# A change to a kernel

A Trainium2 kernel in raw Bass. Each change is traced through the code before it is run; then its result is given, and at the end why.

## The inputs

From the reference program:

~~~python
D_MODEL = 1024
BATCH = 1
SEQ = 1024
DEPTH = 1
DEC_BATCH = 8
DEC_SEQ = 8
PAST_LEN = 8192
PAGE_SIZE = 128
CONV_K = 3
CONV_CH = D_MODEL // 2
GLA_HEADS = 4
GLA_DK = D_MODEL // 8
GLA_DV = D_MODEL // 4
GLA_QK = GLA_HEADS * GLA_DK
GLA_V = GLA_HEADS * GLA_DV
GLA_LOWRANK = 16
GLA_TAU = 16.0
GLA_CHUNK = 64
CM_GROUPS = 4
CM_CHUNK = 128
CM_GCH = D_MODEL // 8
CM_CH = CM_GROUPS * CM_GCH
SPLIT_SIZES = (CONV_CH, CONV_CH, CONV_CH,
               GLA_QK, GLA_QK, GLA_V, GLA_V, GLA_LOWRANK,
               CM_CH, CM_CH,
               D_MODEL, D_MODEL, D_MODEL)
D_IN = sum(SPLIT_SIZES)
MOE_GROUPS = 8
EXPERTS_PER_GROUP = 8
N_EXPERTS = MOE_GROUPS * EXPERTS_PER_GROUP
TOP_K = 2
D_EXPERT = D_MODEL // 4
MOE_BLOCK = 128
EPS = 1e-6
kernel_name = 'hybrid_conv_gla_chunkmlp_hiermoe_step'
~~~

The reference program's inputs, by name, type and shape:

~~~text
x_prompt: float32 [1, 1024, 1024]
x_sample: float32 [8, 8, 1024]
state_conv: float32 [1, 8, 2, 512]
state_gla: float32 [1, 8, 4, 128, 256]
norm1_g: float32 [1, 1024]
w_in: float32 [1, 1024, 8720]
conv_w: float32 [1, 3, 512]
gla_a2: float32 [1, 16, 512]
gla_a_b: float32 [1, 512]
gla_norm_g: float32 [1, 256]
cm_norm_g: float32 [1, 4, 128]
cm_ws: float32 [1, 4, 128, 128]
cm_b: float32 [1, 4, 128]
proj_a: float32 [1, 512, 1024]
proj_b: float32 [1, 1024, 1024]
proj_c: float32 [1, 512, 1024]
w_out: float32 [1, 1024, 1024]
norm2_g: float32 [1, 1024]
router_group_w: float32 [1, 1024, 8]
router_group_b: float32 [1, 8]
router_expert_w: float32 [1, 1024, 64]
router_expert_b: float32 [1, 64]
exp_w1: float32 [1, 64, 1024, 256]
exp_w3: float32 [1, 64, 1024, 256]
exp_w2: float32 [1, 64, 256, 1024]
final_norm_g: float32 [1024]
~~~

## The kernel

This version passes the check below. Parts that the changes do not touch are left out, as marked.

~~~python
import concourse.bass as bass
from concourse import mybir
from contextlib import ExitStack
F32 = mybir.dt.float32
F32R = mybir.dt.float32r
I32 = mybir.dt.int32
ALU = mybir.AluOpType
ACT = mybir.ActivationFunctionType
AX = mybir.AxisListType
P = 128
D = 1024
KD = D // P
# ... lines 13 to 15 left out
NTOK = SEQ + NDEC
# ... lines 17 to 20 left out
HEADS, DK, DV = 4, 128, 256
CHUNK = 64
# ... lines 23 to 26 left out
NE = GROUPS * EPG
DE = 256
# ... lines 29 to 34 left out
NPAD = NT * P
BR = 64
NSLOT = 2 * NTOK
NOVF = (NSLOT - 1) // BR
NBLK = NE + NOVF
# ... lines 40 to 45 stand in the diff
          gla_norm_g, cm_norm_g, cm_ws, cm_b, proj_a, proj_b, proj_c, w_out, norm2_g,
          rg_w, rg_b, re_w, re_b, exp_w1, exp_w3, exp_w2, final_g,
          y_prompt, y_sample, conv_p, gla_p, conv_s, gla_s, chunk_v):
    def dram(name, shape, dt=F32):
        return nc.dram_tensor(name, shape, dt, kind="Internal").ap()
# ... lines 51 to 53 left out
    mixT = dram("mixT", (D, NTOK))
    x2d = dram("x2d", (NTOK, D))
    xn2d = dram("xn2d", (NTOK, D))
    table = dram("slot_table", (BR * NBLK, 1), I32)
    yb = dram("yb", (NBLK * BR, D))
# ... lines 59 to 62 left out
    with ctx:
        def sem(name):
            return ctx.enter_context(nc.semaphore(name))
        def sem2(name):
            return [sem(f"{name}{i}") for i in range(2)]
        def sbuf(stack):
            return lambda name, shape, dt=F32: stack.enter_context(nc.sbuf_tensor(name, shape, dt))
# ... lines 70 to 76 left out
        tidx = keep("tidx", [BR, NBLK], I32)
# ... lines 78 to 80 left out
        sb = sbuf(ph)
# ... lines 82 to 88 left out
        sb = sbuf(ph1)
# ... lines 90 to 99 left out
        sb = sbuf(ph1)
# ... lines 101 to 120 left out
        sb = sbuf(ph)
# ... lines 122 to 157 left out
        sb = sbuf(ph)
# ... lines 159 to 162 left out
        PL = [sb(f"PL{i}", [P, 16, P], F32R) for i in range(2)]
# ... lines 164 to 170 left out
        sb = sbuf(ph)
# ... lines 172 to 190 left out
        sb = sbuf(ph)
        gmx = sb("gmx", [P, NT, 1])
# ... lines 193 to 218 left out
        dsti = sb("dsti", [P, 2, NT], I32)
        ovx = sb("ovx", [1, NOVF, NE])
        iV = sb("iV", [1, NOVF, NE], I32)
        ioV = sb("ioV", [1, NOVF, NE])
        ovn = sb("ovn", [1, NOVF + 1])
# ... lines 224 to 246 stand in the diff
        slot = sb("slot", [P, NT], I32)
# ... lines 248 to 255 stand in the diff
        FY = [sb(f"FY{i}", [P, 2, D]) for i in range(2)]
        FS = [sb(f"FS{i}", [P, D]) for i in range(2)]
        FO = [sb(f"FO{i}", [P, D]) for i in range(2)]
        jf = sb("jf", [P, D])
        gt6 = [sb(f"gt6{i}", [P, 2]) for i in range(2)]
# ... lines 261 to 265 left out
        ps = ctx.enter_context(nc.psum_tensor("ps", [P, 8, 512], F32))
        s_bar = sem("phase_done")
        s_const = sem("constants_ready")
        s_alone = {e.engine: sem(f"alone_{n}") for n, e in
                   (("sp", nc.sync), ("pool", nc.gpsimd), ("dve", nc.vector), ("pe", nc.tensor))}
        def barrier(eng, k):
            eng.drain().then_inc(s_bar, 1)
            eng.wait_ge(s_bar, 5 * k)
        def wait_alone(eng, sem_, value):
            eng.wait_ge(sem_, value)
            eng.sem_inc(s_alone[eng.engine], 1)
        def wait_if_any(eng, sem_, value):
            if not (isinstance(value, int) and value <= 0):
                eng.wait_ge(sem_, value)
        def turn_of(st, j, buffers=2):
# ... lines 281 to 283 left out
        yz_ready, yz_st = sem("zeros_ready"), sem("zeros_stored")
        x_in, g1_in = sem2("x_in"), sem("norm1_gain_in")
        rms_ready, xn_ready, xt_done = sem("rms_ready"), sem("xn_ready"), sem("xn_transposed")
        xh_ready, xl_ready = sem("xh_ready"), sem("xl_ready")
        w_in_s = sem2("w_chunk_in")
        wh_ready, wl_ready, w_used = sem("wh_ready"), sem("wl_ready"), sem("w_used")
        t_mm, t_ev, t_st = sem("tok_product"), sem("tok_evacuated"), sem2("tok_stored")
        f_mm, f_ev, f_st = sem("feat_product"), sem("feat_evacuated"), sem2("feat_stored")
        a_in, a_mm = (sem(f"lowrank_{n}") for n in ("in", "product"))
        cv_in, cv_st, cv_z = sem("conv_in"), sem("conv_stored"), sem("conv_done")
        cm_in, cm_wd0, cm_w, cm_wt, cm_wc = (sem(f"mlp_{n}") for n in ("in", "zeroed_and_masked", "diag_in", "w_transposed", "w_copied"))
        cm_sq, cm_rt, cm_v, cm_mm, cm_z, cm_st, cm_u, cm_vc = (
            sem(f"mlp_{n}") for n in ("v_squares", "v_rms", "v_normed", "mixed", "done", "stored", "u_in", "v_copied"))
        g_in, g_din, g_pin, g_r = sem2("gla_in"), sem("gla_decay_in"), sem("gla_qk_in"), sem("gla_gain_in")
        g_c, g_a, g_zc, g_z, g_b, g_e, g_q = (
            sem(f"gla_{n}") for n in ("consts", "decay_product", "decay_copied", "decay_ln", "decay_sum", "decay_exp", "qk"))
        g_kp, g_kc, g_u, g_s = (sem(f"gla_{n}") for n in ("k_transposed", "k_copied", "update", "state"))
        g_ap, g_am, g_o = (sem(f"gla_{n}") for n in ("scores", "scores_masked", "out"))
        g_kz = sem("gla_k_masked")
        g_rg, g_rt, g_n, g_tp, g_tc = (sem(f"gla_{n}") for n in ("r_gain", "out_rms", "out_normed", "out_transposed", "done"))
        g_st, g_sv = sem2("gla_stored"), sem("gla_states_stored")
        z_in, z_hi, z_lo = [sem(f"z_in{i}") for i in range(NZ)], sem("z_hi"), sem("z_lo")
        p_in, p_hi, p_lo, p_mm, p_ev = (sem(f"proj_{n}") for n in ("in", "hi", "lo", "product", "gated"))
        sg_in, mix_ready, mix_st = sem("gate_in"), sem("mix_ready"), sem("mix_stored")
        wo_in, wo_hi, wo_lo, m_in, m_hi, m_lo = [sem(f"wo_in{i}") for i in range(4)], sem("wo_hi"), sem("wo_lo"), sem2("mix_in"), sem("mix_hi"), sem("mix_lo")
        r4_in, o_mm, x2_ready, x2_rms, n2_ready, n2_tp, n2_tc, l_mm, l_ready = (
            sem(n) for n in ("router_in", "out_product", "x2_ready", "x2_rms", "xn2_ready", "xn2_transposed", "xn2_copied", "logit_product", "logits_ready"))
# ... lines 311 to 321 stand in the diff
            def __init__(self, turn, slot):
                self.t, self.s, self.n = turn, slot, turn * 2 + slot
                self.static = isinstance(turn, int)
                self.first = self.static and turn == 0
            def ahead(self, d):
                return Step(self.t + (self.s + d) // 2, (self.s + d) % 2)
            def within(self, n):
                return not self.static or 0 <= self.n < n
        def steps(eng, body, n, ends=False):
            body(Step(0, 0))
            body(Step(0, 1))
            last = n // 2 - ends
            if last > 1:
                with eng.Fori(1, last) as t:
                    body(Step(t, 0))
                    body(Step(t, 1))
            if ends:
                body(Step(last, 0))
# ... lines 340 to 349 stand in the diff
        T_TURNS = [(C_V, 2), (C_R, 2), (C_VV, 1)]
        F_TURNS = [(C_H, 4), (C_K, 1), (C_U, 1), (C_G, 6)]
        NTC = 2 * sum(n for _, n in T_TURNS)
        NFC = 2 * sum(n for _, n in F_TURNS)
        F0 = NTC // 2
        GATES0 = F0 + 6
        def chunks(eng, all_turns, base, body, base0=None):
            base0 = base if base0 is None else base0
            for col, n in all_turns:
                lo = 0
                if base == base0 or n == 1:
                    for s in range(2):
                        body(col, Step(0, s), Step(base, s), Step(base - base0, s))
                    lo = 1
                if n > lo:
                    with eng.Fori(lo, n) as t:
                        for s in range(2):
                            body(col, Step(t, s), Step(t + base, s), Step(t + (base - base0), s))
                base += n
        def gate_chunks(eng, body, before, middle, after, n=6):
            def turn(t, work):
                if work:
                    before(t)
                body(C_G, Step(t, 0), Step(t + GATES0, 0), Step(t + (GATES0 - F0), 0))
                if work:
                    middle(t)
                body(C_G, Step(t, 1), Step(t + GATES0, 1), Step(t + (GATES0 - F0), 1))
                if work:
                    after(t)
# ... lines 379 to 395 left out
        def _(sp):
            sp.dma_start(g1b[:], norm1_g[0:1, :].to_broadcast([P, D])).then_inc(g1_in, 16)
# ... lines 398 to 402 left out
            def load_w(col, st, all_, here):
                if not all_.first:
                    sp.wait_ge(wl_ready, all_.n - 1)
                sp.dma_start(RAW[st.s][:], w_in_v[:, :, bass.ds(st.n * CW + col, CW)]).then_inc(w_in_s[st.s], 16)
# ... lines 407 to 426 left out
            def conv_load(c):
                for to, base in ((cH, C_H), (cG, C_CG), (cB, C_BG)):
                    sp.dma_start(to, feat[bass.ds(c * P + base, P), :]).then_inc(cv_in, 16)
                sp.dma_start(cwt[:], conv_w[0][:, bass.ds(c * P, P)].rearrange("k p -> p k")).then_inc(cv_in, 16)
                for b in range(2):
                    sp.dma_start(cps[:, :, b], state_conv[0][:, b, bass.ds(c * P, P)].rearrange("s p -> p s")).then_inc(cv_in, 16)
            def conv_store(c):
                sp.wait_ge(cv_z, c + 1)
                sp.dma_start(zT[bass.ds(c * P, P), :], cout).then_inc(cv_st, 16)
                sp.dma_start(conv_p[0, 0][:, bass.ds(c * P, P)].rearrange("k p -> p k"), cpp[:, SEQ:SEQ + 2]).then_inc(cv_st, 16)
# ... lines 437 to 439 left out
            def mlp_load(c):
                sp.dma_start(uT, feat[bass.ds(c * P + C_U, P), :]).then_inc(cm_u, 16)
            def mlp_store(c):
                sp.wait_ge(cm_z, c + 1)
                sp.dma_start(zT[bass.ds(c * P + 12 * P, P), :], zc[:]).then_inc(cm_st, 16)
# ... lines 445 to 468 left out
            def load_qk(st):
                h = st.n
                wait_if_any(sp, g_q, h * 2)
                sp.dma_start(a2h[:], gla_a2[0][:, bass.ds(h * P, P)]).then_inc(g_din, 16)
                sp.dma_start(abh[:], gla_a_b[0:1, bass.ds(h * P, P)].rearrange("a p -> p a")).then_inc(g_din, 16)
                sp.dma_start(qT[:], feat[bass.ds(h * P + C_Q, P), :]).then_inc(g_pin, 16)
                sp.dma_start(kT[:], feat[bass.ds(h * P + C_K, P), :]).then_inc(g_pin, 16)
            def load_head(st):
                h, s = st.n, st.s
                for to, base in ((vt[s], 0), (rt[s], 1024)):
                    sp.dma_start(to[:, 0:NFULL, :], tokd[0:SEQ, bass.ds(h * DV + base, DV)]
                                 .rearrange("(t p) c -> p t c", p=P)).then_inc(g_in[s], 16)
                    sp.dma_start(to[0:NDEC, NFULL, :], tokd[SEQ:NTOK, bass.ds(h * DV + base, DV)]).then_inc(g_in[s], 16)
                sp.dma_start(Sd[s][:], state_gla[0][:, bass.ds(h, 1)].rearrange("s a d e -> d (s a) e")).then_inc(g_in[s], 16)
# ... lines 483 to 487 left out
            def gla(st):
# ... lines 489 to 497 left out
                sp.dma_start(gla_p[0, 0][bass.ds(h, 1)].rearrange("a d e -> (a d) e"), S[:, NCHUNK, :]).then_inc(g_sv, 16)
                sp.dma_start(gla_s[0][:, bass.ds(h, 1)].rearrange("s a d e -> d (s a) e"), Sn[:]).then_inc(g_sv, 16)
# ... lines 500 to 506 left out
            def load_weights(st):
                if not (st.first and st.s == 0):
                    sp.wait_ge(p_lo, st.n)
                for k0, kn, w in ((0, 4, proj_a), (4, 8, proj_b), (12, 4, proj_c)):
                    sp.dma_start(PR[:, k0:k0 + kn, :], w[0].rearrange("(k p) c -> p k c", p=P)[:, :, bass.ds(st.n * P, P)]).then_inc(p_in, 16)
# ... lines 512 to 517 left out
            def load_proj(st):
                n = st.n
                again = not (st.first and st.s == 0)
                if again:
                    load_weights(st)
                    sp.wait_ge(mix_ready, n)
                    sp.dma_start(mixT[bass.ds((n - 1) * P, P), :], ymix[1 - st.s]).then_inc(mix_st, 16)
                for b in range(3):
                    sp.dma_start(sg[:, b, :], feat[bass.ds(n * P + C_G + b * D, P), :]).then_inc(sg_in, 16)
# ... lines 527 to 536 left out
            def load_r4():
                sp.dma_start(g2b[:], norm2_g[0:1, :].to_broadcast([P, D])).then_inc(r4_in, 16)
# ... lines 539 to 552 left out
                load_wo(i)
            load_m(Step(0, 1), P)
            load_r4()
            with sp.Fori(1, NFULL // 2) as t:
                load_m(Step(t, 0), P)
# ... lines 558 to 590 stand in the diff
                r0 = SEQ if rows < P else st.n * P
                sp.dma_start(FX[st.s][0:rows], x2d[bass.ds(r0, rows), :]).then_inc(c_in[st.s], 16)
            sp.dma_start(gfb[:], final_g.rearrange("(a n) -> a n", a=1).to_broadcast([P, D])).then_inc(c_g, 16)
            load_c(Step(0, 0), P)
            load_c(Step(0, 1), P)
            barrier(sp, 6)
            n_more = sp.value_load(eovf[0:1, NOVF:NOVF + 1], min_val=0, max_val=NOVF)
            with sp.If(n_more > 0):
# ... lines 599 to 605 stand in the diff
                load_c(Step(t, 1), P)
            load_c(Step(NFULL // 2, 0), NDEC)
            barrier(sp, 8)
        @block.gpsimd
        def _(pool):
# ... lines 611 to 617 left out
            def store_zeros(part):
                pool.wait_ge(yz_ready, 1)
                b0, n = NE + part * (NOVF // 3), NOVF // 3 if part < 2 else NOVF - 2 * (NOVF // 3)
                pool.dma_start(yb[b0 * BR:(b0 + n) * BR, :].rearrange("(b p) c -> p b c", p=BR),
                               yt[0:BR, 0:D].rearrange("p (a c) -> p a c", a=1).to_broadcast([BR, n, D])).then_inc(yz_st, 16)
            def store_t(col, st, all_, here):
                base = {C_V: 0, C_R: 1024, C_VV: 2048}[col]
                pool.wait_ge(t_ev, all_.n * NT + NT)
                cols = bass.ds(st.n * CW + base, CW)
# ... lines 627 to 629 left out
            def store_f(col, st, all_, here):
                pool.wait_ge(f_ev, here.n * 2 + 2)
                pool.dma_start(feat[bass.ds(st.n * CW + col, CW), :].rearrange("(a p) n -> p a n", p=P), OF[st.s][:]).then_inc(f_st[st.s], 16)
# ... lines 633 to 683 left out
            def r_gain(st):
                pool.wait_ge(g_in[st.s], st.t * 80 + 80)
                pool.tensor_tensor(rt[st.s][:], rt[st.s][:], rg[:].rearrange("p (a c) -> p a c", a=1).to_broadcast([P, NT, DV]),
                                   ALU.mult).then_inc(g_rg, 1)
# ... lines 688 to 712 left out
            def store_n2(st, rows):
                pool.wait_ge(n2_ready, st.n + 1)
                pool.dma_start(x2d[tok(st.n, rows), :], X2[st.s][0:rows]).then_inc(n2_st[st.s], 16)
                pool.dma_start(xn2d[tok(st.n, rows), :], N2[st.s][0:rows]).then_inc(n2_st[st.s], 16)
# ... lines 717 to 724 left out
            pool.memset(XG[0][:], 0.0)
            pool.memset(XG[1][:], 0.0)
# ... lines 727 to 729 left out
            for t in range(NT):
                for k in range(2):
                    pool.indirect_dma_start(out=table[:, :], out_offset=bass.IndirectOffsetOnAxis(ap=dsti[:, k, t:t + 1], axis=0),
                                            in_=slot[:, t:t + 1], in_offset=None,
                                            bounds_check=BR * NBLK - 1, oob_is_err=False).then_inc(r_sc, 16)
# ... lines 735 to 754 stand in the diff
                with pool.Fori(0, n_more) as j:
                    gather(More(j), lag=1)
            barrier(pool, 7)
            def gather_c(st, rows):
# ... lines 759 to 761 left out
                pool.tensor_copy(cix[s][:], yrow[:, :, bass.ds(n, 1)].rearrange("p k a -> p (k a)")).then_inc(c_ix, 1)
                wait_alone(pool, c_ix, n + 1)
                for k in range(2):
                    pool.indirect_dma_start(out=FY[s][0:rows, k, :], out_offset=None, in_=yb[:, :],
                                            in_offset=bass.IndirectOffsetOnAxis(ap=cix[s][0:rows, k:k + 1], axis=0),
                                            bounds_check=NBLK * BR - 1, oob_is_err=False).then_inc(cy_in[s], 16)
# ... lines 768 to 773 left out
            def move_c(st):
                gather_c(st.ahead(2), P)
                store_c(st, P)
            steps(pool, move_c, NFULL - 2)
# ... lines 778 to 785 left out
        def _(act):
            act.wait_ge(s_const, 1)
            def squares(n):
# ... lines 789 to 792 left out
                act.activation(rtt[s][0:rows], ssq[s][0:rows], ACT.Sqrt, bias=epsc[0:rows], scale=1.0 / D).then_inc(rms_ready, 1)
            def x_high(n):
                s, rows = n % 2, rows_of(n)
                act.wait_ge(xt_done, n + 1)
                act.activation(XH[:, :, tok(n, rows)], xpos(s)[:, :, 0:rows], ACT.Copy).then_inc(xh_ready, 1)
            def split_w(all_):
# ... lines 799 to 802 left out
                act.activation(WH[s][:], RAW[s][:], ACT.Copy).then_inc(wh_ready, 1)
# ... lines 804 to 847 left out
            act.activation(wsT[:], ps[:, 6, :].rearrange("p (g t) -> p g t", g=NCH), ACT.Copy).then_inc(cm_wc, 1)
            act.activation(wsdT[:], ps[0:NDEC, 7, 0:NCH * NDEC].rearrange("p (g t) -> p g t", g=NCH), ACT.Copy).then_inc(cm_wc, 1)
# ... lines 850 to 856 left out
            act.activation(smz[:], ps[:, 6, 0:NCH * NDEC].rearrange("p (g t) -> p g t", g=NCH), ACT.Copy).then_inc(cm_wc, 1)
# ... lines 858 to 864 left out
            act.activation(WH[0][:, :, 0:P], RAW[0][:, :, 0:P], ACT.Copy).then_inc(wh_ready, 1)
# ... lines 866 to 892 left out
            def k_copy(st, j):
                rows, b = rows_of(j), turn_of(st, j, 3)
                act.wait_ge(g_kp, st.n * NT + (j + 1))
                act.activation(ket[b][0:rows], ps[0:rows, 3, 0:P], ACT.Copy).then_inc(g_kc, 1)
# ... lines 897 to 903 left out
            def out_copy(st, j):
# ... lines 905 to 908 left out
                act.activation(zb[st.s][:, :, j * P:j * P + rows], ps[:, 4, 0:DV].rearrange("p (a t) -> p a t", a=2)[:, :, 0:rows],
                               ACT.Copy).then_inc(g_tc, 1)
# ... lines 911 to 916 left out
            def gla(st):
                nxt = st.ahead(1)
                more = nxt.within(HEADS)
# ... lines 920 to 934 left out
            def hi_z(n):
                act.wait_ge(z_in[n % NZ], n // NZ * 16 + 16)
                act.activation(ZH[:, n, :], zr[n % NZ], ACT.Copy).then_inc(z_hi, 1)
            def hi_p(st):
# ... lines 939 to 941 left out
                act.activation(PH[st.s][:], PR[:], ACT.Copy).then_inc(p_hi, 1)
# ... lines 943 to 950 left out
            def hi_wo(i):
                act.wait_ge(wo_in[i], 16)
                act.activation(WOH[:, 2 * i:2 * i + 2, :], WOR[:, 2 * i:2 * i + 2, :], ACT.Copy).then_inc(wo_hi, 1)
            def hi_m(st, rows):
# ... lines 955 to 957 left out
                act.activation(MH[st.s][:, :, 0:rows], MR[st.s][:, :, 0:rows], ACT.Copy).then_inc(m_hi, 1)
            def norm2(st, rows, meanwhile):
# ... lines 960 to 962 left out
                act.activation(rt4[0:rows], ss4[0:rows], ACT.Sqrt, bias=epsc[0:rows], scale=1.0 / D).then_inc(x2_rms, 1)
# ... lines 964 to 967 left out
                act.activation(NTt[:, :, 0:rows], ps[:, 4:6, :].rearrange("p b (k t) -> p (b k) t", k=4)[:, :, 0:rows], ACT.Copy).then_inc(n2_tc, 1)
# ... lines 969 to 973 left out
            steps(act, lambda st: norm2(st, P, lambda: hi_m(st.ahead(2), P)), NFULL - 2)
            norm2(Step(NFULL // 2 - 1, 0), P, lambda: hi_m(Step(NFULL // 2, 0), NDEC))
            norm2(Step(NFULL // 2 - 1, 1), P, lambda: None)
            norm2(Step(NFULL // 2, 0), NDEC, lambda: None)
            barrier(act, 4)
            act.wait_ge(r_df, 1)
# ... lines 980 to 1053 stand in the diff
                act.activation(jf[0:rows], FS[st.s][0:rows], ACT.Square, accum_out=ss6[0:rows])
                act.drain()
                act.activation(rt6[0:rows], ss6[0:rows], ACT.Sqrt, bias=epsc[0:rows], scale=1.0 / D).then_inc(c_rms, 1)
            token_tiles(act, norm_f)
            barrier(act, 8)
        @block.vector
        def _(dve):
# ... lines 1061 to 1063 left out
            def normalise(n):
# ... lines 1065 to 1070 left out
                dve.scalar_tensor_tensor(out=XN[s][0:rows], in0=X[s][0:rows], scalar=rst[s][0:rows], in1=g1b[0:rows],
                                         op0=ALU.mult, op1=ALU.mult).then_inc(xn_ready, 1)
            def x_low(n):
                s, rows = n % 2, rows_of(n)
                dve.wait_ge(xh_ready, n + 1)
                dve.tensor_tensor(XL[:, :, tok(n, rows)], xpos(s)[:, :, 0:rows], XH[:, :, tok(n, rows)].bitcast(F32),
                                  ALU.subtract).then_inc(xl_ready, 1)
            def low_w(col, st, all_, here):
                dve.wait_ge(wh_ready, all_.n + 1)
                dve.tensor_tensor(WL[st.s][:], RAW[st.s][:], WH[st.s][:].bitcast(F32), ALU.subtract).then_inc(wl_ready, 1)
# ... lines 1081 to 1098 left out
            dve.tensor_tensor(vvt[:], vvt[:], cmg[:].rearrange("p (a c) -> p a c", a=1).to_broadcast([P, NT, CONV_CH]), ALU.mult).then_inc(cm_v, 1)
            chunks(dve, F_TURNS[2:3], F0 + 5, low_w, F0)
            def conv(c):
# ... lines 1102 to 1114 left out
                dve.tensor_tensor(cout, cB, cout, ALU.mult).then_inc(cv_z, 1)
            def mlp(c):
# ... lines 1117 to 1126 left out
                dve.tensor_tensor(zc[:], zc[:], uT, ALU.mult).then_inc(cm_z, 1)
            def conv_and_copy(c):
# ... lines 1129 to 1135 left out
                dve.tensor_copy(zc[:, 0:SEQ].rearrange("p (n t) -> p n t", t=P), vvt[:, 0:NFULL, bass.ds(c * P, P)]).then_inc(cm_vc, 1)
            gate_chunks(dve, low_w, nothing, conv_and_copy, mlp)
            dve.wait_ge(wh_ready, NTC + NFC + 1)
            dve.tensor_tensor(WL[0][:, :, 0:P], RAW[0][:, :, 0:P], WH[0][:, :, 0:P].bitcast(F32), ALU.subtract).then_inc(wl_ready, 1)
# ... lines 1140 to 1170 left out
            def state(st, c):
# ... lines 1172 to 1175 left out
                dve.scalar_tensor_tensor(out=S[:, c + 1, :], in0=S[:, c, :], scalar=eb[st.s][:, last:last + 1], in1=ps[:, 5 + c % 2, 0:DV],
                                         op0=ALU.mult, op1=ALU.add).then_inc(g_s, 1)
# ... lines 1178 to 1183 left out
            def state_d(st, q):
                dve.wait_ge(g_u, st.n * per + (NCHUNK + q + 1))
                last = SEQ + q * DEC_T + DEC_T - 1
                dve.scalar_tensor_tensor(out=Sn[:, q, :], in0=Sd[st.s][:, q, :], scalar=eb[st.s][:, last:last + 1], in1=ps[:, 5 + q % 2, 0:DV],
                                         op0=ALU.mult, op1=ALU.add).then_inc(g_s, 1)
# ... lines 1189 to 1201 left out
            def gla(st):
                nxt = st.ahead(1)
                more = nxt.within(HEADS)
# ... lines 1205 to 1270 left out
            def resid(st, rows, meanwhile):
# ... lines 1272 to 1279 left out
                dve.scalar_tensor_tensor(out=N2[s][0:rows], in0=X2[s][0:rows], scalar=rs4[0:rows], in1=g2b[0:rows], op0=ALU.mult, op1=ALU.mult).then_inc(n2_ready, 1)
# ... lines 1281 to 1283 left out
            def logit_bias(st, rows):
                n = st.n
                dve.wait_ge(l_mm, n + 1)
                dve.tensor_tensor(lgt[0:rows, bass.ds(n, 1), :].rearrange("p a c -> p (a c)"), ps[0:rows, 6, 0:GROUPS + NE], rb[0:rows], ALU.add).then_inc(l_ready, 1)
# ... lines 1288 to 1307 left out
            dve.tensor_tensor(gva[:], lg, gmx[:].to_broadcast(wide), ALU.subtract).then_inc(r_df, 1)
# ... lines 1309 to 1322 left out
            dve.tensor_tensor(gd[:], v12[1][:], v12[0][:], ALU.subtract).then_inc(r_df, 1)
# ... lines 1324 to 1374 left out
            dve.scalar_tensor_tensor(out=rank[:], in0=hib[:], scalar=-float(BR), in1=rank[:], op0=ALU.mult, op1=ALU.add)
# ... lines 1376 to 1378 left out
            dve.scalar_tensor_tensor(out=cum[:], in0=tE[:], scalar=float(BR), in1=rank[:], op0=ALU.mult, op1=ALU.add)
            dve.scalar_tensor_tensor(out=hib[:], in0=rank[:], scalar=float(NBLK), in1=tE[:], op0=ALU.mult, op1=ALU.add)
            dve.drain()
            for k in range(2):
                for rows, to in ((cum, dsty), (hib, dst)):
                    dve.tensor_tensor(tE[:], oh[k][:], rows[:], ALU.mult)
# ... lines 1385 to 1394 left out
            dve.tensor_tensor(ovx[:], ove[0:1, :].rearrange("p (a e) -> p a e", a=1).to_broadcast([1, NOVF, NE]), ioV[:], ALU.is_le)
            dve.drain()
            dve.tensor_reduce(ovn[:, 0:NOVF], ovx[:], AX.X, ALU.add)
            dve.tensor_copy(ovn[:, NOVF:NOVF + 1], ove[0:1, NE - 1:NE])
            dve.drain()
# ... lines 1400 to 1457 stand in the diff
                n, s = st.n, st.s
                dve.wait_ge(c_in[s], st.t * 16 + 16)
                dve.wait_ge(cy_in[s], st.t * 32 + 32)
                dve.tensor_copy(gt6[s][:], gates[:, bass.ds(n, 1), :].rearrange("p a k -> p (a k)"))
                dve.drain()
                if not st.first:
                    dve.wait_ge(c_out, n - 1)
                dve.scalar_tensor_tensor(out=FS[s][0:rows], in0=FY[s][0:rows, 0, :], scalar=gt6[s][0:rows, 0:1], in1=FX[s][0:rows], op0=ALU.mult, op1=ALU.add)
                dve.drain()
                dve.scalar_tensor_tensor(out=FS[s][0:rows], in0=FY[s][0:rows, 1, :], scalar=gt6[s][0:rows, 1:2], in1=FS[s][0:rows], op0=ALU.mult, op1=ALU.add)
# ... lines 1468 to 1473 left out
                dve.scalar_tensor_tensor(out=FO[s][0:rows], in0=FS[s][0:rows], scalar=rs6[0:rows], in1=gfb[0:rows], op0=ALU.mult, op1=ALU.mult).then_inc(c_out, 1)
# ... lines 1475 to 1477 left out
        def _(pe):
# ... lines 1479 to 1485 left out
            def three(out, hi, lo, mhi, mlo, start, stop):
                pe.matmul(out, hi, mhi, start=start, stop=False)
                pe.matmul(out, hi, mlo, start=False, stop=False)
                return pe.matmul(out, lo, mhi, start=False, stop=stop)
# ... lines 1490 to 1572 left out
            def update(st, j):
                b = turn_of(st, j, 3)
                pe.wait_ge(g_kc, st.n * NT + (j + 1))
                for c in (2 * j, 2 * j + 1):
                    lo = (c % 2) * CHUNK
                    wait_if_any(pe, g_s, st.n * per + (c - 1))
                    pe.matmul(ps[:, 5 + c % 2, 0:DV], ket[b][lo:lo + CHUNK, :], vt[st.s][lo:lo + CHUNK, j, :], start=True, stop=True).then_inc(g_u, 1)
# ... lines 1580 to 1607 left out
            def gla(st):
                nxt = st.ahead(1)
                more = nxt.within(HEADS)
# ... lines 1611 to 1675 left out
            def out_tile(st):
                out_mm(st.ahead(1), P)
                if not (st.first and st.s == 0):
                    logits(st.ahead(-1), P)
                router(st, P)
            steps(pe, out_tile, NFULL - 2)
# ... lines 1682 to 1685 left out
            router(last4.ahead(1), P)
            logits(last4.ahead(1), P)
# ... lines 1688 to 1692 left out
            half = NT * NE // 2
            mflat, cflat = msk[:].rearrange("p t e -> p (t e)"), cum[:].rearrange("p t e -> p (t e)")
            for b in range(2):
                c = slice(b * half, (b + 1) * half)
                pe.matmul(ps[:, b, 0:half], ltri[:], mflat[:, c], start=True, stop=False)
# ... lines 1698 to 1752 stand in the diff
                with pe.Fori(0, n_more) as j:
                    st = More(j)
                    x_t(st)
                    h_mul(st)
                    h_t(st)
                    y_mul(st)
            barrier(pe, 7)
            barrier(pe, 8)
_INS = ['x_prompt', 'x_sample', 'state_conv', 'state_gla', 'norm1_g', 'w_in', 'conv_w', 'gla_a2', 'gla_a_b',
        'gla_norm_g', 'cm_norm_g', 'cm_ws', 'cm_b', 'proj_a', 'proj_b', 'proj_c', 'w_out', 'norm2_g',
        'router_group_w', 'router_group_b', 'router_expert_w', 'router_expert_b',
        'exp_w1', 'exp_w3', 'exp_w2', 'final_norm_g']
_OUTS = [(1, SEQ, D), (DEC_B, DEC_T, D), (1, 1, 2, CONV_CH), (1, 1, HEADS, DK, DV),
# ... lines 1766 to 1777 left out
    for i, shape in enumerate(_OUTS):
# ... lines 1779 to 1782 left out
~~~

## The check

Each version is built for the chip and then run in the instruction-level simulator with its race detector on. The run must end, and the outputs must be finite and agree with the reference within bounds. A version can fail by a data race, a semaphore race, a deadlock, NaN or inf, wrong values, a read of memory that it has not written, or a refusal by the build. The simulator fills memory that was never written with NaN and refuses most reads of bytes that still belong to an earlier tile.

## Change 1, to the kernel above

~~~diff
--- before.py
+++ after.py
@@ -40,6 +40,7 @@
 NOWHERE = 1 << 20
 EMPTY = 4 * NTOK
 BR_BITS = BR.bit_length() - 1
+RING = 4
 def rows_of(tile):
     return P if tile < NFULL else NDEC
 def trunk(nc, x_prompt, x_sample, state_conv, state_gla, norm1_g, w_in, conv_w, gla_a2, gla_a_b,
@@ -224,23 +225,19 @@
         ph.close()
         ph = ExitStack()
         sb = sbuf(ph)
-        E1H, E1L, E2H, E2L = ([None, sb(f"{n}1", shape, F32R)] for n, shape in
-                              (("E1H", [P, 2, KD, DE]), ("E1L", [P, 2, KD, DE]), ("E2H", [P, 2, D]), ("E2L", [P, 2, D])))
-        YS = [sb(f"YS{i}", [BR, D]) for i in range(2)]
-        E1H[0] = sb("E1H0", [P, 2, KD, DE], F32R)
-        E1L[0] = sb("E1L0", [P, 2, KD, DE], F32R)
-        E2H[0] = sb("E2H0", [P, 2, D], F32R)
-        E2L[0] = sb("E2L0", [P, 2, D], F32R)
         XG = [sb(f"XG{i}", [BR, D]) for i in range(2)]
-        XTH = [sb(f"XTH{i}", [P, KD, P], F32R) for i in range(2)]
-        XTL = [sb(f"XTL{i}", [P, KD, P], F32R) for i in range(2)]
+        XT = [sb(f"XT{i}", [P, KD, BR]) for i in range(2)]
         sil = sb("sil", [BR, DE])
         hid = sb("hid", [BR, DE])
-        HTH = sb("HTH", [P, 2, P], F32R)
-        HTL = sb("HTL", [P, 2, P], F32R)
+        HT = sb("HT", [P, 2, BR])
+        YS = [sb(f"YS{i}", [P, D // 2]) for i in range(2)]
+        FX = [sb(f"FX{i}", [P, D]) for i in range(2)]
+        gfb = sb("gfb", [P, D])
         gix = [sb(f"gix{i}", [BR, 1], I32) for i in range(2)]
-        E1 = [sb(f"E1{i}", [P, 2, KD, DE]) for i in range(2)]
-        E2 = [sb(f"E2{i}", [P, 2, D]) for i in range(2)]
+        sb("below_ring", [P, 7168])
+        E1 = [sb(f"E1{i}", [P, 2, KD, DE]) for i in range(RING)]
+        E2 = [sb(f"E2{i}", [P, 2, D]) for i in range(RING)]
+        sb("above_ring", [P, 2048])
         iE = sb("iE", [P, NT, NE], I32)
         ioE = sb("ioE", [P, NT, NE])
         one64 = sb("one64", [P, NE])
@@ -248,8 +245,6 @@
         ltri = sb("ltri", [P, P])
         onesm = sb("onesm", [P, P])
         emp = sb("emp", [BR, NBLK], I32)
-        FX = [sb(f"FX{i}", [P, D]) for i in range(2)]
-        gfb = sb("gfb", [P, D])
         ph.close()
         ph = ExitStack()
         sb = sbuf(ph)
@@ -311,11 +306,11 @@
         n2_st = sem2("xn2_stored")
         r_c, r_df, r_ex, r_msk, r_mm, r_dst, r_tab, r_sc = (
             sem(f"route_{n}") for n in ("consts", "differences", "exponentials", "mask", "ranks", "rows", "table", "table_filled"))
-        e_in = [sem2(f"expert_w{w}_in") for w in (1, 3, 2)]
+        e13_in = [sem(f"expert_w1_w3_in{i}") for i in range(RING)]
+        e2_in = [sem(f"expert_w2_in{i}") for i in range(RING)]
         xg_in, y_st, i_gx = sem2("x_gathered"), sem2("y_stored"), sem("gather_index")
-        e1_hi, e1_lo, e2_hi, e2_lo = sem("e1_hi"), sem("e1_lo"), sem("e2_hi"), sem("e2_lo")
-        xg_tp, xth, xtl, h_mm, h_sig, h_ready, h_tp, hth, htl, y_mm, y_ready = (
-            sem(f"e_{n}") for n in ("x_transposed", "x_hi", "x_lo", "h_product", "h_silu", "h_ready", "h_transposed", "h_hi", "h_lo", "y_product", "y_ready"))
+        xg_tp, xt_c, h_mm, h_sig, h_ready, h_tp, ht_c, y_mm, y_ready = (
+            sem(f"e_{n}") for n in ("x_transposed", "x_copied", "h_product", "h_silu", "h_ready", "h_transposed", "h_copied", "y_product", "y_ready"))
         cy_in, c_ix = sem2("c_y_in"), sem("c_index")
         c_in, c_g, c_sum, c_rms, c_out, c_st = sem2("c_in"), sem("c_gain"), sem("c_sum"), sem("c_rms"), sem("c_out"), sem2("c_stored")
         class Step:
@@ -340,10 +335,32 @@
                 body(Step(last, 1))
             if n % 2:
                 body(Step(n // 2, 0))
-        class More(Step):
+        class Expert:
+            def __init__(self, turn, slot):
+                self.t, self.s, self.n = turn, slot, turn * RING + slot
+                self.b, self.u = slot % 2, turn * (RING // 2) + slot // 2
+                self.static = isinstance(turn, int)
+            def ahead(self, d):
+                return Expert(self.t + (self.s + d) // RING, (self.s + d) % RING)
+            def within(self):
+                return not self.static or 0 <= self.n < NE
+            def after(self, n):
+                return not self.static or self.n >= n
+        class More(Expert):
             def __init__(self, j):
-                self.t, self.s, self.n = j + NE // 2, 0, j + NE
-                self.static = self.first = False
+                self.t, self.s, self.n = j + NE // RING, 0, j + NE
+                self.b, self.u = 0, j + NE // 2
+                self.static = False
+        def experts(eng, body, lo=0, hi=NE // RING, ends=True):
+            def turn(t, slots=range(RING)):
+                for s in slots:
+                    body(Expert(t, s))
+            if lo == 0:
+                turn(0)
+            with eng.Fori(max(lo, 1), hi - ends) as t:
+                turn(t)
+            if ends:
+                turn(hi - 1)
         def token_tiles(eng, body):
             steps(eng, lambda st: body(st, P), NFULL)
             body(Step(NFULL // 2, 0), NDEC)
@@ -558,33 +575,28 @@
                 load_m(Step(t, 1), P)
             load_m(Step(NFULL // 2, 0), NDEC)
             barrier(sp, 4)
-            def load_expert(e, s, wait):
+            def load_expert(e, s):
                 for i, w in enumerate((exp_w1, exp_w3)):
-                    wait(i)
-                    sp.dma_start(E1[s][:, i, :, :], w[0][bass.ds(e, 1)].rearrange("a (p k) c -> p (a k) c", k=KD)).then_inc(e_in[i][s], 16)
-                wait(2)
-                sp.dma_start(E2[s][:], exp_w2[0][bass.ds(e, 1)].rearrange("a (p k) c -> p (a k) c", k=2)).then_inc(e_in[2][s], 16)
+                    sp.dma_start(E1[s][:, i, :, :], w[0][bass.ds(e, 1)].rearrange("a (p k) c -> p (a k) c", k=KD)).then_inc(e13_in[s], 16)
+            def load_expert_out(e, s):
+                sp.dma_start(E2[s][:], exp_w2[0][bass.ds(e, 1)].rearrange("a (p k) c -> p (a k) c", k=2)).then_inc(e2_in[s], 16)
             def expert(st):
-                def wait(i):
-                    if not st.first:
-                        if i < 2:
-                            sp.wait_ge(e1_lo, st.n * 2 - 3 + i)
-                        else:
-                            sp.wait_ge(e2_lo, st.n - 1)
-                load_expert(st.n, st.s, wait)
-            expert(Step(0, 0))
-            expert(Step(0, 1))
+                if st.after(RING):
+                    sp.wait_ge(h_mm, st.n - (RING - 1))
+                load_expert(st.n, st.s)
+                if st.after(RING):
+                    sp.wait_ge(y_mm, st.n - (RING - 1))
+                load_expert_out(st.n, st.s)
+            expert(Expert(0, 0))
             sp.wait_ge(r_c, 1)
             sp.dma_start(table.rearrange("(p b) a -> p (b a)", p=BR), emp[:]).then_inc(r_tab, 16)
-            expert(Step(1, 0))
+            for s in range(1, RING):
+                expert(Expert(0, s))
             sp.wait_ge(r_sc, 16 * 2 * NT)
             sp.dma_start(tidx[:], table.rearrange("(p b) a -> p (b a)", p=BR)).then_inc(r_tab, 16)
             sp.wait_ge(r_tab, 32)
             barrier(sp, 5)
-            expert(Step(1, 1))
-            with sp.Fori(2, NE // 2) as t:
-                expert(Step(t, 0))
-                expert(Step(t, 1))
+            experts(sp, expert, lo=1, ends=False)
             def load_c(st, rows):
                 if not st.first:
                     sp.wait_ge(c_sum, st.n - 1)
@@ -599,7 +611,8 @@
                 with sp.Fori(0, n_more) as j:
                     e = sp.value_load(eovf[0:1, bass.ds(j, 1)], min_val=0, max_val=NE - 1)
                     sp.wait_ge(y_ready, j + NE)
-                    load_expert(e, 0, lambda i: None)
+                    load_expert(e, 0)
+                    load_expert_out(e, 0)
             barrier(sp, 7)
             with sp.Fori(1, NFULL // 2) as t:
                 load_c(Step(t, 0), P)
@@ -735,20 +748,16 @@
             pool.wait_ge(r_sc, 16 * 2 * NT)
             barrier(pool, 5)
             def gather(st, lag=2):
-                n, s = st.n, st.s
-                if lag == 1 or not st.first:
+                n, b = st.n, st.b
+                if lag == 1 or st.after(2):
                     pool.wait_ge(xg_tp, n + 1 - lag)
-                    pool.wait_ge(xg_in[s], st.t * 16)
-                pool.tensor_copy(gix[s][:], tidx[:, bass.ds(n, 1)]).then_inc(i_gx, 1)
+                    pool.wait_ge(xg_in[b], st.u * 16)
+                pool.tensor_copy(gix[b][:], tidx[:, bass.ds(n, 1)]).then_inc(i_gx, 1)
                 wait_alone(pool, i_gx, n + 1)
-                pool.indirect_dma_start(out=XG[s][:], out_offset=None, in_=xn2d[:, :],
-                                        in_offset=bass.IndirectOffsetOnAxis(ap=gix[s][:, 0:1], axis=0),
-                                        bounds_check=NTOK - 1, oob_is_err=False).then_inc(xg_in[s], 16)
-            gather(Step(0, 0))
-            gather(Step(0, 1))
-            with pool.Fori(1, NE // 2) as t:
-                gather(Step(t, 0))
-                gather(Step(t, 1))
+                pool.indirect_dma_start(out=XG[b][:], out_offset=None, in_=xn2d[:, :],
+                                        in_offset=bass.IndirectOffsetOnAxis(ap=gix[b][:, 0:1], axis=0),
+                                        bounds_check=NTOK - 1, oob_is_err=False).then_inc(xg_in[b], 16)
+            experts(pool, gather, ends=False)
             barrier(pool, 6)
             n_more = pool.value_load(eovf[0:1, NOVF:NOVF + 1], min_val=0, max_val=NOVF)
             with pool.If(n_more > 0):
@@ -980,74 +989,37 @@
             act.activation(gex[:], gva[:], ACT.Exp).then_inc(r_ex, 1)
             act.wait_ge(r_df, 2)
             act.activation(gd[:], gd[:], ACT.Exp).then_inc(r_ex, 1)
-            def split1(st, i, lag=2):
-                act.wait_ge(e_in[i][st.s], st.t * 16 + 16)
-                if i == 0 and (lag == 1 or not st.first):
-                    act.wait_ge(h_mm, st.n + 1 - lag)
-                act.activation(E1H[st.s][:, i], E1[st.s][:, i], ACT.Copy).then_inc(e1_hi, 1)
-            def split2(st, lag=2):
-                act.wait_ge(e_in[2][st.s], st.t * 16 + 16)
-                if lag == 1 or not st.first:
-                    act.wait_ge(y_mm, st.n + 1 - lag)
-                act.activation(E2H[st.s][:], E2[st.s][:], ACT.Copy).then_inc(e2_hi, 1)
-            split1(Step(0, 0), 0)
-            split1(Step(0, 0), 1)
-            split2(Step(0, 0))
             barrier(act, 5)
-            def x_hi(st):
-                act.wait_ge(xg_tp, st.n + 1)
-                act.activation(XTH[st.s][:, :, 0:BR], ps[:, 0, :].rearrange("p (k t) -> p k t", k=KD), ACT.Copy).then_inc(xth, 1)
             def silu(st):
                 act.wait_ge(h_mm, st.n + 1)
-                if not (st.first and st.s == 0):
+                if st.after(1):
                     act.wait_ge(h_ready, st.n)
-                act.activation(sil[:], ps[0:BR, 2 + st.s, 0:DE], ACT.Silu).then_inc(h_sig, 1)
+                act.activation(sil[:], ps[BR:P, 2 + st.b, 0:DE], ACT.Silu).then_inc(h_sig, 1)
             def y_out(st):
-                act.wait_ge(y_mm, st.n + 1)
-                if not st.first:
-                    act.wait_ge(y_st[st.s], st.t * 16)
-                act.activation(YS[st.s][:], ps[0:BR, 5:7, :].rearrange("p b n -> p (b n)"), ACT.Copy).then_inc(y_ready, 1)
-                act.wait_ge(y_ready, st.n + 1)
-                act.dma_start(yb[bass.ds(st.n * BR, BR), :], YS[st.s][:]).then_inc(y_st[st.s], 16)
-            def h_hi(st):
-                act.wait_ge(h_tp, st.n + 1)
-                act.activation(HTH[:, :, 0:BR], ps[:, 4, 0:2 * BR].rearrange("p (a t) -> p a t", a=2), ACT.Copy).then_inc(hth, 1)
-            x_hi(Step(0, 0))
+                n, b = st.n, st.b
+                act.wait_ge(y_mm, n + 1)
+                if st.after(2):
+                    act.wait_ge(y_st[b], st.u * 32)
+                act.activation(YS[b][:], ps[:, 5 + b, :], ACT.Copy).then_inc(y_ready, 1)
+                act.wait_ge(y_ready, n + 1)
+                for i in range(2):
+                    act.dma_start(yb[bass.ds(n * BR, BR), i * 512:(i + 1) * 512], YS[b][i * BR:(i + 1) * BR, :]).then_inc(y_st[b], 16)
             def expert(st):
-                nxt, prev, before = st.ahead(1), st.ahead(-1), st.ahead(-2)
-                more = nxt.within(NE)
-                if more:
-                    split1(nxt, 0)
-                if prev.within(NE):
-                    h_hi(prev)
-                if more:
-                    split1(nxt, 1)
-                if before.within(NE):
-                    y_out(before)
                 silu(st)
-                if more:
-                    x_hi(nxt)
-                if not (st.first and st.s == 0):
-                    split2(st)
-            steps(act, expert, NE, ends=True)
-            h_hi(Step(NE // 2 - 1, 1))
-            y_out(Step(NE // 2 - 1, 0))
-            y_out(Step(NE // 2 - 1, 1))
-            for s in range(2):
-                act.wait_ge(y_st[s], 16 * (NE // 2))
+                if st.after(1):
+                    y_out(st.ahead(-1))
+            experts(act, expert)
+            y_out(Expert(NE // RING - 1, RING - 1))
+            for b in range(2):
+                act.wait_ge(y_st[b], 32 * (NE // 2))
             barrier(act, 6)
             n_more = act.value_load(eovf[0:1, NOVF:NOVF + 1], min_val=0, max_val=NOVF)
             with act.If(n_more > 0):
                 with act.Fori(0, n_more) as j:
                     st = More(j)
-                    split1(st, 0, lag=1)
-                    split1(st, 1, lag=1)
-                    split2(st, lag=1)
-                    x_hi(st)
                     silu(st)
-                    h_hi(st)
                     y_out(st)
-                    act.wait_ge(y_st[0], (j + (1 + NE // 2)) * 16)
+                    act.wait_ge(y_st[0], (j + (1 + NE // 2)) * 32)
             barrier(act, 7)
             def norm_f(st, rows):
                 act.wait_ge(c_sum, st.n + 1)
@@ -1400,58 +1372,37 @@
             dve.tensor_scalar(ovn[:, 0:NOVF], ovn[:, 0:NOVF], float(NE - 1), None, ALU.min)
             dve.drain()
             dve.tensor_copy(eovf[:], ovn[:])
-            def low1(st, i):
-                dve.wait_ge(e1_hi, st.n * 2 + (i + 1))
-                dve.tensor_tensor(E1L[st.s][:, i], E1[st.s][:, i], E1H[st.s][:, i].bitcast(F32), ALU.subtract).then_inc(e1_lo, 1)
-            def low2(st):
-                dve.wait_ge(e2_hi, st.n + 1)
-                dve.tensor_tensor(E2L[st.s][:], E2[st.s][:], E2H[st.s][:].bitcast(F32), ALU.subtract).then_inc(e2_lo, 1)
-            for b in XTH + XTL + [HTH, HTL]:
-                dve.memset(b[:, :, BR:].bitcast(F32), 0.0)
-            low1(Step(0, 0), 0)
-            low1(Step(0, 0), 1)
-            low2(Step(0, 0))
             barrier(dve, 5)
-            def x_lo(st):
-                dve.wait_ge(xth, st.n + 1)
-                dve.tensor_tensor(XTL[st.s][:, :, 0:BR], ps[:, 0, :].rearrange("p (k t) -> p k t", k=KD), XTH[st.s][:, :, 0:BR].bitcast(F32), ALU.subtract).then_inc(xtl, 1)
+            def x_copy(st):
+                dve.wait_ge(xg_tp, st.n + 1)
+                if st.after(2):
+                    dve.wait_ge(h_mm, st.n - 1)
+                dve.tensor_copy(XT[st.b][:], ps[:, st.b, :].rearrange("p (k t) -> p k t", k=KD)).then_inc(xt_c, 1)
             def hidden(st):
                 dve.wait_ge(h_sig, st.n + 1)
-                if not (st.first and st.s == 0):
+                if st.after(1):
                     dve.wait_ge(h_tp, st.n)
-                dve.tensor_tensor(hid[:], ps[0:BR, 2 + st.s, DE:2 * DE], sil[:], ALU.mult).then_inc(h_ready, 1)
-            def h_lo(st):
-                dve.wait_ge(hth, st.n + 1)
-                dve.tensor_tensor(HTL[:, :, 0:BR], ps[:, 4, 0:2 * BR].rearrange("p (a t) -> p a t", a=2), HTH[:, :, 0:BR].bitcast(F32), ALU.subtract).then_inc(htl, 1)
-            x_lo(Step(0, 0))
+                dve.tensor_tensor(hid[:], ps[0:BR, 2 + st.b, 0:DE], sil[:], ALU.mult).then_inc(h_ready, 1)
+            def h_copy(st):
+                dve.wait_ge(h_tp, st.n + 1)
+                if st.after(1):
+                    dve.wait_ge(y_mm, st.n)
+                dve.tensor_copy(HT[:], ps[:, 4, 0:2 * BR].rearrange("p (a t) -> p a t", a=2)).then_inc(ht_c, 1)
+            x_copy(Expert(0, 0))
             def expert(st):
-                nxt, prev = st.ahead(1), st.ahead(-1)
-                more = nxt.within(NE)
-                if prev.within(NE) and not (prev.first and prev.s == 0):
-                    low2(prev)
-                if more:
-                    low1(nxt, 0)
-                if prev.within(NE):
-                    h_lo(prev)
-                if more:
-                    low1(nxt, 1)
                 hidden(st)
-                if more:
-                    x_lo(nxt)
-            steps(dve, expert, NE, ends=True)
-            low2(Step(NE // 2 - 1, 1))
-            h_lo(Step(NE // 2 - 1, 1))
+                if st.ahead(1).within():
+                    x_copy(st.ahead(1))
+                h_copy(st)
+            experts(dve, expert)
             barrier(dve, 6)
             n_more = dve.value_load(eovf[0:1, NOVF:NOVF + 1], min_val=0, max_val=NOVF)
             with dve.If(n_more > 0):
                 with dve.Fori(0, n_more) as j:
                     st = More(j)
-                    low1(st, 0)
-                    low1(st, 1)
-                    low2(st)
-                    x_lo(st)
+                    x_copy(st)
                     hidden(st)
-                    h_lo(st)
+                    h_copy(st)
             barrier(dve, 7)
             dve.wait_ge(c_g, 16)
             def combine(st, rows):
@@ -1698,55 +1649,55 @@
                 pe.matmul(ps[:, b, 0:half], onesm[:], cflat[:, c], start=False, stop=True)
             pe.matmul(ps[:, 2, 0:NE], onesm[:], tot[:], start=True, stop=True).then_inc(r_mm, 1)
             barrier(pe, 5)
-            xgp = ps[:, 0, :].rearrange("p (k t) -> p k t", k=KD)
             def x_t(st):
-                n, s = st.n, st.s
-                if not (st.first and s == 0):
-                    pe.wait_ge(xtl, n)
-                wait_alone(pe, xg_in[s], st.t * 16 + 16)
-                xg = XG[s][:].rearrange("p (q k) -> p k q", k=KD)
+                n, b = st.n, st.b
+                if st.after(2):
+                    pe.wait_ge(xt_c, n - 1)
+                wait_alone(pe, xg_in[b], st.u * 16 + 16)
+                xg = XG[b][:].rearrange("p (q k) -> p k q", k=KD)
+                xgp = ps[:, b, :].rearrange("p (k t) -> p k t", k=KD)
                 for k in range(KD):
                     last = pe.transpose(xgp[:, k, :], xg[:, k, :], ident[0:BR, 0:BR])
                 last.then_inc(xg_tp, 1)
             def h_mul(st):
-                n, s = st.n, st.s
-                pe.wait_ge(xtl, n + 1)
-                pe.wait_ge(e1_lo, n * 2 + 2)
-                if not st.first:
+                n, s, b = st.n, st.s, st.b
+                pe.wait_ge(xt_c, n + 1)
+                pe.wait_ge(e13_in[s], st.t * 32 + 32)
+                if st.after(2):
                     pe.wait_ge(h_ready, n - 1)
                 for k in range(KD):
-                    last = three(ps[:, 2 + s, :], XTH[s][:, k, :], XTL[s][:, k, :], E1H[s][:, :, k, :], E1L[s][:, :, k, :], k == 0, k == KD - 1)
+                    pe.matmul(ps[0:BR, 2 + b, 0:DE], XT[b][:, k, :], E1[s][:, 1, k, :], start=(k == 0), stop=(k == KD - 1))
+                    last = pe.matmul(ps[BR:P, 2 + b, 0:DE], XT[b][:, k, :], E1[s][:, 0, k, :], start=(k == 0), stop=(k == KD - 1))
                 last.then_inc(h_mm, 1)
             def h_t(st):
                 n = st.n
-                if not (st.first and st.s == 0):
-                    pe.wait_ge(htl, n)
+                if st.after(1):
+                    pe.wait_ge(ht_c, n)
                 wait_alone(pe, h_ready, n + 1)
                 hv = hid[:].rearrange("p (q k) -> p k q", k=2)
                 for k in range(2):
                     last = pe.transpose(ps[:, 4, k * BR:(k + 1) * BR], hv[:, k, :], ident[0:BR, 0:BR])
                 last.then_inc(h_tp, 1)
             def y_mul(st):
-                n, s = st.n, st.s
-                pe.wait_ge(htl, n + 1)
-                pe.wait_ge(e2_lo, n + 1)
-                if not (st.first and s == 0):
-                    pe.wait_ge(y_ready, n)
-                for b in range(2):
-                    for k in range(2):
-                        c = slice(b * 512, (b + 1) * 512)
-                        last = three(ps[:, 5 + b, :], HTH[:, k, :], HTL[:, k, :], E2H[s][:, k, c], E2L[s][:, k, c], k == 0, k == 1)
+                n, s, b = st.n, st.s, st.b
+                pe.wait_ge(ht_c, n + 1)
+                pe.wait_ge(e2_in[s], st.t * 16 + 16)
+                if st.after(2):
+                    pe.wait_ge(y_ready, n - 1)
+                for k in range(2):
+                    for i in range(2):
+                        last = pe.matmul(ps[i * BR:(i + 1) * BR, 5 + b, :], HT[:, k, :], E2[s][:, k, i * 512:(i + 1) * 512], start=(k == 0), stop=(k == 1))
                 last.then_inc(y_mm, 1)
-            x_t(Step(0, 0))
+            x_t(Expert(0, 0))
             def expert(st):
                 h_mul(st)
-                if st.ahead(1).within(NE):
+                if st.ahead(1).within():
                     x_t(st.ahead(1))
-                if st.ahead(-1).within(NE):
+                if st.after(1):
                     y_mul(st.ahead(-1))
                 h_t(st)
-            steps(pe, expert, NE, ends=True)
-            y_mul(Step(NE // 2 - 1, 1))
+            experts(pe, expert)
+            y_mul(Expert(NE // RING - 1, RING - 1))
             barrier(pe, 6)
             n_more = pe.value_load(eovf[0:1, NOVF:NOVF + 1], min_val=0, max_val=NOVF)
             with pe.If(n_more > 0):
~~~

### Trace

1. Hunks in order.
 - `RING = 4` is added.
 - The expert SBUF phase is rebuilt: `XG`, `XT`, `sil`, `hid`, `HT`, `YS`, `FX`, `gfb`, `gix`, a 28 KiB filler `below_ring`, four `E1`/`E2` slots, an 8 KiB filler `above_ring`, then `iE` and the rest. `FX` and `gfb` leave the end of the phase.
 - Semaphores: `e13_in`, `e2_in`, `xt_c`, `ht_c` replace the hi/lo ones.
 - `Expert`, `More` and `experts` handle turns of four.
 - SP loads the ring, with waits on `h_mm` and `y_mm`.
 - Pool gathers by `b` and `u`.
 - ACT loses the splits; `silu` reads PSUM partitions 64 to 127; `YS` becomes [128, 512].
 - DVE copies `XT` and `HT` whole.
 - PE uses plain fp32 matmuls, banks 0/1, 2/3, 4 and 5/6.

2. Index arithmetic. For n = 4t+s, `b = s % 2` is n mod 2 and `u = turn * 2 + slot // 2` is n // 2. Expert 5 (t=1, s=1) has b=1, u=2; expert 63 has b=1, u=31. `More(j)` has n=64+j, t=16+j, u=32+j, b=0: slot 0 was loaded 16 times and XG[0] was gathered 32 times, so the counts continue exactly.

3. Can SP overwrite a ring slot still in use? Expert 4 waits `h_mm >= 1`, which is expert 0's last up-product, then `y_mm >= 1`. Expert 63 waits for 60, which is expert 59, slot 3. `e13_in[s]` gains 32 per load and PE waits `st.t * 32 + 32`. Slot s is reloaded only after the product that waited for its full count, so no later increment can stand in for an earlier one. Closed.

4. PSUM rotation. `x_t(n)` waits `xt_c >= n-1` (copy of n-2, same bank). `x_copy` waits `h_mm >= n-1` before rewriting `XT[b]`. `h_mul` waits `h_ready >= n-1`, and `hidden(n-2)` itself waited on `h_sig`, so both ACT and DVE have left bank 2+b. `y_mul` waits `y_ready >= n-1`. `h_t` waits `ht_c >= n` for bank 4. All close for n = 2, 33 and 63.

5. Two accumulation groups are open in one bank: `ps[0:BR, 2 + b, 0:DE]` and `ps[BR:P, ...]`, both with `start`. Does the second start clear the first? The Trainium skill's PSUM page says clearing covers bank × quadrants written, and groups in different quadrants are independent. Partitions 0-63 and 64-127 share no quadrant. The same holds for bank 5+b. Closed.

6. The overflow loop keeps b=0, so lags of two need other cover. `x_t(n)` follows `h_mul(n-1)`, which waited `xt_c >= n`. `y_mul(n)` waits `e2_in`, whose load followed SP's `y_ready >= j + NE`, meaning expert n-1 is evacuated. `x_copy(n)` follows `hidden(n-1)`, which depends on `h_mm >= n`. Closed.

7. `y_out`: two DMAs give 32 per turn; expert 2 waits `y_st[0] >= 32`, and the end waits 32·32 = 1024. Rows 0-63 of `YS` carry columns 0-511 and rows 64-127 the rest, matching `y_mul`'s `i`. Closed.

8. SBUF placement. Bytes per partition from the phase base: `XG` 0-8192, `XT` 8192-12288, `sil` to 13312, `hid` to 14336, `HT` to 14848, `YS` to 18944, `FX0` 18944-23040, `FX1` 23040-27136, `gfb` 27136-31232. Question: who else uses these bytes while `FX` and `gfb` live?

9. The printed lines after `emp` are `ph.close()`, `ph = ExitStack()`, `sb = sbuf(ph)`, then `FY`, `FS`, `FO`, `jf`. The combine phase therefore reuses the released bytes from the same base: `FY` 0-16384, `FS0` 16384-20480, `FS1` 20480-24576, `FO0` 24576-28672, `FO1` 28672-32768, `jf` to 36864. `FX` and `gfb` are allocated in the closed phase but used in this one: `combine` reads `FX[s]` beside `FS[s]`, and the final product reads `gfb` into `FO[s]`. Formerly the expert phase put far more than 36 KiB below them: `E1H[1]` and `E1L[1]` alone take 32 KiB, `E2H[1]` and `E2L[1]` 16 KiB more. Now `FX0` overlaps `FS0` on 18944-20480 and `FS1` on 20480-23040; `FX1` overlaps `FS1` and `FO0`; `gfb` overlaps `FO0` and `FO1`.

10. Does some wait order the overlap? First trips: tile 0 writes `FS0`, then `c_sum` rises. SP's `load_c(Step(1, 0), P)` waits only `c_sum >= 1` and writes `FX0` by DMA. ACT's `norm_f` waits the same `c_sum >= 1` and reads `FS[0]`; DVE later reads `FS[0]` for `FO[0]`. Nothing makes the DMA wait for ACT's read or that DVE read. Tile 1's writes of `FS1` also hit `FX0` bytes with no order against the same DMA. The same pattern holds for every turn to `NFULL // 2`. Unordered accesses on common bytes follow on every schedule.

11. Values suffer too: the first `FO0` write destroys `gfb`'s first 1536 bytes. Those accesses are ordered by DVE's `c_g` wait and the drains in `combine`, so they would likely show as a refused read of bytes that belong to `FO0` rather than as a race.

12. A second place: `pool.memset(XG[0][:], 0.0)` runs before Pool's `barrier(pool, 5)`, and `XG` now lies at the base where `gmx` and the other routing tensors lie; those are live until barrier 5. The old layout had 56 KiB in front of `XG`. The neighbouring Pool lines are left out, so whether a wait stands before the memset cannot be read. It is possible, earlier than step 10, and also an unordered overlap.

13. Weighing: ring, counts and PSUM hold. The moved `FX`/`gfb` collide with the combine buffers on any schedule, and the race detector is expected to report that, or the `XG` memset over routing tensors, before values are compared. Wrong values are the second choice. A data race is forecast.

Verdict before the run: it fails with a data race (chance of passing: 4 in 100).

### Result

The version failed with a data race.

~~~text
RaceCondition: Single-core race (core 0)
WRITE(XG0) without proper synchronization with prior op READ(gmx) which is DVE instruction #549, but this WRITE is only synchronized with DVE instructions through #546.
Prior Instruction I-4132 : DVE TensorTensor out=[dt.float32@gtm_set:[[72, 128], [1, 72]]] in=[dt.float32@lgt_set:[[648, 128], [72, 9], [1, 8]], dt.float32@gmx_set:[[9, 128], [1, 9], [0, 8]]] op=AluOpType.is_equal 
Current Instruction I-1134 :  PL Memset out=[dt.float32@XG0_set:[[1024, 64], [1, 1024]]] mode=Const constant=0 
~~~

## Trying a fix

Step 12 found it: WRITE(XG0), Pool's memset, lacks order against DVE #549's READ(gmx), being synchronized only through #546. XG needs bytes above the routing tensors, without moving the ring. Steps 9 to 11's FX/gfb overlap with the combine buffers needs mending too.

~~~diff
--- before.py
+++ after.py
@@ -226,5 +226,4 @@
         ph = ExitStack()
         sb = sbuf(ph)
-        XG = [sb(f"XG{i}", [BR, D]) for i in range(2)]
         XT = [sb(f"XT{i}", [P, KD, BR]) for i in range(2)]
         sil = sb("sil", [BR, DE])
@@ -232,11 +231,9 @@
         HT = sb("HT", [P, 2, BR])
         YS = [sb(f"YS{i}", [P, D // 2]) for i in range(2)]
-        FX = [sb(f"FX{i}", [P, D]) for i in range(2)]
-        gfb = sb("gfb", [P, D])
         gix = [sb(f"gix{i}", [BR, 1], I32) for i in range(2)]
-        sb("below_ring", [P, 7168])
+        sb("below_ring", [P, 12288])
         E1 = [sb(f"E1{i}", [P, 2, KD, DE]) for i in range(RING)]
         E2 = [sb(f"E2{i}", [P, 2, D]) for i in range(RING)]
-        sb("above_ring", [P, 2048])
+        XG = [sb(f"XG{i}", [BR, D]) for i in range(2)]
         iE = sb("iE", [P, NT, NE], I32)
         ioE = sb("ioE", [P, NT, NE])
@@ -246,4 +243,6 @@
         onesm = sb("onesm", [P, P])
         emp = sb("emp", [BR, NBLK], I32)
+        FX = [sb(f"FX{i}", [P, D]) for i in range(2)]
+        gfb = sb("gfb", [P, D])
         ph.close()
         ph = ExitStack()
~~~

XG takes the 8192 bytes of above_ring; below_ring grows by 20480 bytes for XG, FX and gfb, so the ring and iE keep their addresses. FX and gfb return behind emp, far above the combine buffers, and the phase still ends below its old end. The risk is that the memset, likely after barrier 4, meets an earlier tensor above the ring, or that a hidden fault in the new pipeline shows. Neither is expected. Chance of passing: 86 in 100.

The patched version passed the check.

The run confirms that both moves together pass; it was not run on a chip. The patch cures the fault: the memset and the routing reads no longer share bytes, and no wait is added. `above_ring` is given up, its bytes now hold `XG`; the ring stays. The hunks for `FX` and `gfb` were not tested alone. "likely after barrier 4" guesses at left-out lines. Moving the memsets behind `barrier(pool, 5)` would also part them from routing (not run).

## Why change 1 failed

The rule, from the message and the code: memory reused from a closed phase may be written only after the last read and the last write of those bytes there. Before change 1 the same memset stood in the same place, and placement protected it: E1H, E1L, E2H, E2L and the old YS, 104 KiB, lay in front of `XG`. On a chip, the Trainium skill's architecture page calls unsynchronised access by independent engines a real hazard.

The trace in hindsight. The forecast was right, but its first-ranked cause was not the reported one: step 13 put the `FX`/`gfb` collision first, while step 12 left the `XG` memset as "possible". Step 12 is false in "The old layout had 56 KiB in front of `XG`": 32 + 16 + 8 + 16 + 16 + 8 + 8 gives 104 KiB. It also left open whether a wait stood in the left-out Pool lines; the message settles that no sufficient one did. The collision of steps 8 to 11 recounts correctly, but no run shows it as a race. The patched version does not have it against the printed buffers: `FX` and `gfb` lie behind `emp`, above the ring, while `FY` to `jf` end at byte 36864.

To carry over. When a change reorders allocations in a phase that reuses a closed phase's space, check every buffer written before the phase barrier, an early memset included, against the tensors still being read or written at the same bytes. Check also every buffer that is used after its own phase is closed against the buffers of the next phase.
